# A change to a kernel

A Trainium2 kernel in raw Bass. Each change is traced through the code before it is run; then its result is given, and at the end why.

## The inputs

From the reference program:

~~~python
D_MODEL = 1024
BATCH = 1
SEQ = 1024
DEPTH = 2
N_META = 16
D_MIX = 1024
FOURIER_HEADS = 4
FOURIER_HEAD_DIM = 64
D_FOURIER = FOURIER_HEADS * FOURIER_HEAD_DIM
POOL_WINDOWS = (2, 4, 8, 16)
N_POOL_GROUPS = 4
POOL_GROUP_DIM = 64
D_POOL = N_POOL_GROUPS * POOL_GROUP_DIM
MLA_HEADS = 4
QK_NOPE_DIM = 128
QK_ROPE_DIM = 64
V_HEAD_DIM = 128
D_ATTN = MLA_HEADS * V_HEAD_DIM
Q_LORA_RANK = 384
KV_LORA_RANK = 256
ROPE_THETA = 10000.0
QUERY_BLOCK = 128
NORM_EPS = 1e-6
IN_SIZES = (D_FOURIER, D_FOURIER, D_POOL, D_POOL, Q_LORA_RANK, KV_LORA_RANK, QK_ROPE_DIM, D_ATTN)
D_IN = 2 * D_FOURIER + 2 * D_POOL + Q_LORA_RANK + KV_LORA_RANK + QK_ROPE_DIM + D_ATTN
DEPTH_2 = 1
PLE_DIM = 256
N_BRANCHES = 4
BRANCH_WIDTH = D_MODEL // 4
HEAD_DIM = 64
N_HEADS = BRANCH_WIDTH // HEAD_DIM
S5_GROUP_CH = 16
S5_GROUPS = BRANCH_WIDTH // S5_GROUP_CH
S5_STATE = 64
RWKV_DECAY_LORA = 64
RWKV_AAA_LORA = 64
RWKV_GATE_LORA = 128
D_FF = 4 * D_MODEL
QBLOCK = 128
LN_EPS = 1e-5
def setup_inputs(seed=0):
    out = dict(first_inputs(seed))
    for name, value in second_inputs(seed + 1).items():
        if name != "x":
            out[name + "_2"] = value
    return out
def setup_inputs(seed=0):
    import zlib
    import numpy as np
    out = dict(_drawn_inputs(seed))
    spreads = {}
    factors = {'q_norm_w': 3.501, 'kv_norm_w': 2.747}
    for name, (base, spread) in spreads.items():
        noise = np.random.default_rng([zlib.crc32(name.encode()), seed]).standard_normal(out[name].shape)
        drawn = base * np.exp(spread * noise) if base else spread * noise
        out[name] = __import__('jax').numpy.asarray(drawn.astype(out[name].dtype))
    for name, factor in factors.items():
        out[name] = (out[name] * factor).astype(out[name].dtype)
    return out
~~~

## The kernel

This version passes the check below. Parts that the changes do not touch are left out, as marked.

~~~python
from contextlib import ExitStack, contextmanager
from functools import partial
import math
import numpy as np
import concourse.bass as bass
from concourse import mybir
F32 = mybir.dt.float32
I32 = mybir.dt.int32
FR = mybir.dt.float32r
ACT = mybir.ActivationFunctionType
ALU = mybir.AluOpType
AX = mybir.AxisListType.X
# ... lines 13 to 38 left out
class Core:
    def __init__(self, nc, ctx):
        self.nc = nc
        self.ctx = self.whole = ctx
        self.psum = ctx.enter_context(nc.psum_tensor("psum", [P, 8, 512], F32))
        self.named = {}
        self.phases, self.spent, self.opened = 0, (ExitStack(), []), None
        self.tensors = 0
    def sb(self, name, shape, dt=F32, align=64):
        self.tensors += 1
        over = -(-(-self.nc.sbuf_base // 32) * 32) % align
        if over:
            self.ctx.enter_context(self.nc.sbuf_tensor(f"fill_{self.tensors}", [P, over // 4], F32))
        return self.ctx.enter_context(self.nc.sbuf_tensor(f"{name}_{self.tensors}", shape, dt))
    def pair(self, name, shape):
        align = 2048 if shape[-1] == T2 else 64
        hi, lo = self.sb(name + "_hi", shape, FR, align), self.sb(name + "_lo", shape, FR, align)
        return (lambda k: hi[:, k, :]), (lambda k: lo[:, k, :])
    def place(self, name, shape, at, dt=F32):
        base = -(-self.nc.sbuf_base // 32) * 32
        with self.scope():
            if at > base:
                self.tensors += 1
                self.ctx.enter_context(self.nc.sbuf_tensor(f"fill_{self.tensors}", [P, (at - base) // 4], F32))
# ... lines 63 to 97 left out
class Slots:
    def __init__(self, kept, early):
        self.kept, self.early = kept, early
    def __getitem__(self, key):
        rows, m, cols = key
# ... lines 103 to 105 left out
class Mix:
    def __init__(self, rows, last):
        self.rows, self.last = rows, last
# ... lines 109 to 111 left out
class Weights:
    def __init__(self, core, tiles):
        self.core, self.tiles, self.taken = core, tiles, 0
        split = 2 * KT * P * 4
        self.sums = core.place("w_sum", [P, 2, KT, P], -(-core.nc.sbuf_base // 512) * 512 + 2 * split)
        self.raw = core.sb("w_raw", [P, 2, KT, P], align=512)
        self.hi = core.sb("w_hi", [P, 2, KT, P], FR, 512)
        self.lo = core.sb("w_lo", [P, 2, KT, P], FR, 512)
        self.loaded = [core.sem("w_loaded0"), core.sem("w_loaded1")]
        self.hi_done, self.split_done = core.sem("w_hi_done"), core.sem("w_split_done")
        self.tile_done = core.sem("tile_done")
        self.acc_free = [core.sem("acc_free0"), core.sem("acc_free1")]
# ... lines 124 to 126 left out
    def load(self, sp, g):
        if g < len(self.tiles):
            if g >= 2:
                sp.wait_ge(self.split_done, g - 1)
            sp.dma_start(self.raw[:, g % 2], self.tiles[g]).then_inc(self.loaded[g % 2], 16)
# ... lines 132 to 143 left out
    def product(self, g, k, acc, hi, lo, nch, ch, kt=KT):
        nc = self.core.nc
        for part, (w, x) in enumerate(((self.hi, hi), (self.hi, lo), (self.lo, hi))):
# ... lines 147 to 157 left out
        part = FirstTile(core, g0, acc[g0 % 2], hi, lo, nch, ch, src, x_hi, x_lo)
# ... lines 159 to 212 left out
class FirstTile:
    def __init__(self, core, g, acc, hi, lo, nch, ch, src, x_hi, x_lo):
        self.core, self.g, self.acc, self.hi, self.lo, self.nch, self.ch = core, g, acc, hi, lo, nch, ch
        self.src, self.x_hi, self.x_lo = src, x_hi, x_lo
        self.done = 0
        all_but_last = slice(0, (nch - 1) * ch)
        self.pieces = [(k, slice(0, nch * ch)) for k in range(KT - 1)]
        self.pieces += [(KT - 1, all_but_last), (KT - 1, slice((nch - 1) * ch, nch * ch))]
# ... lines 221 to 242 left out
class ScaledProducts:
    AHEAD = 4
    def __init__(self, core, n, hi, lo, src, scale, nch, ch, r, r_cols, rows, sq, follows):
        self.core, self.n, self.hi, self.lo, self.src, self.scale = core, n, hi, lo, src, scale
        self.nch, self.ch, self.r, self.r_cols = nch, ch, r, r_cols
        self.rows, self.sq = rows, sq
        self.ahead = self.AHEAD if follows else 0
        self.squares = [KT - 1] if follows else list(range(KT))
        self.sums_at = 3 if follows else KT - 1
# ... lines 252 to 257 left out
    def sync(self, sp, up_to=None, first=0):
# ... lines 259 to 300 left out
        self.core.nc.vector.scalar_tensor_tensor(out=self.lo(k), in0=self.src(k), scalar=self.scale(k),
                                                 in1=self.hi(k).bitcast(F32), op0=ALU.mult, op1=ALU.subtract) \
# ... lines 303 to 338 left out
    def vector_tile(self, dve, m, dst, scale=1.0):
# ... lines 340 to 361 left out
        rows = InputRows(core, core.nc.vector, slots, more, row_step, sems[-2:])
# ... lines 363 to 483 left out
class PairedProducts:
    A11, A12, S2, S1, S3, S4, A22 = range(7)
    BANKS = (7, 2, 5, 3, 4, 0, 1, 6)
    U, X, V, W = range(4)
# ... lines 488 to 491 left out
    def __init__(self, core, io, hi, lo):
        self.core, self.io, self.hi, self.lo, self.w = core, io, hi, lo, core.weights
        self.quarters = core.place("pair_rows", [P, 6, CH2], 31680)
        self.other = core.place("pair_w", [P, 2, KT, P], S5Inputs.FIN_AT)
        self.temps = core.place("pair_w_sums", [P, 2, KT // 2, P], 188416)
        t_at = 57344
        self.t_hi = core.place("t_hi", [P, 4, KT // 2, CH2], t_at, FR)
        self.t_lo = core.place("t_lo", [P, 4, KT // 2, CH2], t_at + 16 * KT // 2 * CH2, FR)
        self.t_raw = core.place("t_raw", [P, 4, KT // 2, CH2], t_at + 16 * KT // 2 * CH2)
        self.n = len(PAIRS2)
        self.slots, self.before, last = [], [], {}
        for x in range(7 * self.n):
            s = (x + 2) % 4 if x < 7 * self.n // 2 else (x + 2 - 7 * self.n) % 4
            self.slots.append(s)
            self.before.append(last.get(s))
            last[s] = x
    def begin(self, rows, scale, r, wait_plain, semaphores):
        self.rows, self.scale, self.r, self.wait_plain = rows, scale, r, wait_plain
# ... lines 510 to 539 left out
    def load(self, sp, p):
        for n in range(2):
            sp.dma_start(self.raw(p)[:, n], w_tile(self.io, "w_branches_in")(PAIRS2[p][n])) \
                .then_inc(self.pw_in[p % 2], 16)
    def loaded(self, eng, p):
        eng.wait_ge(self.pw_in[p % 2], 32 * (p // 2 + 1))
    def store(self, sp, p, i, step):
        m = PAIRS2[p][0 if i in (self.X, self.V) else 1]
        cols = slice(0, CH2) if i in (self.X, self.U) else slice(CH2, T2)
        sp.wait_ge(self.step, self.STEPS * p + step)
        sp.dma_start(self.io["proj2"][m][:, cols], self.quarter(p, i)).then_inc(self.stored[(4 * p + i) % 6], 16)
    def all_stored(self, eng):
        uses = 4 * self.n
        for n in range(6):
            eng.wait_ge(self.stored[n], 16 * ((uses - n + 5) // 6))
# ... lines 555 to 565 left out
    def scalar_weight(self, act, x):
        p, j = divmod(x, 7)
        if j in (self.S1, self.S3, self.S2, self.S4):
            act.wait_ge(self.w_sums, 4 * p + (self.S1, self.S3, self.S2, self.S4).index(j) + 1)
        else:
            self.loaded(act, p)
        if self.before[x] is not None:
            act.wait_ge(self.done, self.before[x] + 1)
        self.core.nc.scalar.activation(self.ring(self.w.hi, x), self.source(x), ACT.Copy).then_inc(self.w_hi_done, 1)
    def scalar_copy(self, act, p):
        act.wait_ge(self.done, 7 * p + 1)
# ... lines 577 to 579 left out
    def pool_weight(self, pool, x):
        pool.wait_ge(self.w_hi_done, x + 1)
        self.core.nc.gpsimd.tensor_tensor(self.ring(self.w.lo, x), self.source(x),
                                          self.ring(self.w.hi, x).bitcast(F32), ALU.subtract) \
            .then_inc(self.w_lo_done, 1)
    def bank(self, p, j):
        return self.BANKS[(7 * p + j) % 8]
    def tensor_pair(self, pe, p):
        nc = self.core.nc
        for j in range(7):
            x = 7 * p + j
            pe.wait_ge(self.w_lo_done, x + 1)
# ... lines 592 to 599 left out
            for kk in range(KT // 2):
# ... lines 601 to 603 left out
                if p == 0 and j in (self.S1, self.S3, self.S2, self.A22):
                    pe.wait_ge(self.t_lo_done, 4 * kk + (self.S1, self.S3, self.S2, self.A22).index(j) + 1)
# ... lines 606 to 608 left out
            last.then_inc(self.done, 1)
# ... lines 610 to 627 left out
    def vector_weights(self, dve, p):
        nc, raw, half = self.core.nc, self.raw(p), KT // 2
        if p:
            dve.wait_ge(self.w_lo_done, 7 * (p - 1) + self.S1 + 1)
# ... lines 632 to 638 left out
    def vector_last_weight(self, dve, p):
        raw, half = self.raw(p), KT // 2
        dve.wait_ge(self.w_lo_done, 7 * p + self.A12 + 1)
# ... lines 642 to 644 left out
    def vector_add(self, dve, p, j, dst, src):
        dve.wait_ge(self.done, 7 * p + j + 1)
        self.core.nc.vector.tensor_tensor(self.quarter(p, dst), self.core.psum[:, self.bank(p, j), :],
                                          self.quarter(p, src), ALU.add).then_inc(self.step, 1)
    def vector_scale(self, dve, p, i):
        m = PAIRS2[p][0 if i in (self.X, self.V) else 1]
        cols = slice(META, META + CH2) if i in (self.X, self.U) else slice(META + CH2, META + T2)
        scale = ATT_SCALE if m in range(P_ATT, P_FORGET, 3) else 1.0
        self.core.nc.vector.scalar_tensor_tensor(out=self.quarter(p, i), in0=self.quarter(p, i), scalar=scale, in1=self.r[:, cols],
                                                 op0=ALU.mult, op1=ALU.mult).then_inc(self.step, 1)
    def vector_first(self, dve, p):
        before = self.STEPS * p
# ... lines 657 to 666 left out
        before = self.STEPS * p
# ... lines 668 to 679 left out
def branch_products(core, io, hi, lo, stage, sq, h_all, vecs, r, ones, pairs, s5, coming, comes_first):
# ... lines 681 to 687 left out
    with core.phase(*x.SEMAPHORES, "stored0", "stored1", "h_normed", "h_stored", "next_in", *PairedProducts.SEMAPHORES,
                    *s5.SEMAPHORES) as (block, *sems):
        stored0, stored1, h_normed, h_stored, next_in = sems[n:n + 5]
        n_pair = n + 5 + len(PairedProducts.SEMAPHORES)
        pairs.begin(row, lambda k: vecs[:, k:k + 1], r, lambda eng, n: x.wait_read_out(eng, plain - n), sems[n + 5:n_pair])
        s5.begin(sems[n_pair:])
        ready = comes_first(x, *sems[:n])
        stored = [stored0, stored1]
        g0 = x.g0
        def keep_row(sp, k):
            sp.wait_ge(h_normed, k + 1)
            sp.dma_start(io["h_kept"][k], row(k)).then_inc(h_stored, 16)
        @block.sync
        def _(sp):
# ... lines 702 to 706 left out
            pairs.load(sp, 1)
            sp.wait_ge(w.split_done, g0 + plain)
            pairs.load(sp, 0)
            sp.wait_ge(h_normed, 1)
            s5.sync_parameters(sp, io)
# ... lines 712 to 727 stand in the diff
            sp.wait_ge(next_in, 16 * len(coming))
        @block.gpsimd
        def _(pool):
            for g in range(g0 + 1, g0 + plain):
                w.split(pool, g)
            for n in range(7 * pairs.n):
                pairs.pool_weight(pool, n)
# ... lines 735 to 742 stand in the diff
                x.tensor_tile(pe, m, ones)
            for p in range(pairs.n):
                pairs.tensor_pair(pe, p)
        @block.scalar
        def _(act):
            def store(m):
                x.wait_read_out(act, m)
                act.dma_start(io["proj2"][PLAIN2[m]], stage[:, m % 2, :]).then_inc(stored[m % 2], 16)
            x.scalar_start(act, ready)
            pairs.scalar_rows(act, x.x_lo)
            store(0)
            pairs.scalar_sums(act, 0)
            store(1)
            pairs.scalar_sums(act, 1)
            pairs.scalar_sums(act, 2)
            store(2)
            pairs.scalar_sums(act, 3)
            act.wait_ge(w.tile_done, g0 + plain - 1)
            pairs.scalar_weight(act, 0)
            pairs.scalar_weight(act, 1)
            store(3)
# ... lines 764 to 769 stand in the diff
            for p in range(pairs.n):
# ... lines 771 to 781 stand in the diff
            def tile(m):
                if m >= 2:
                    dve.wait_ge(stored[m % 2], 16 * (m // 2))
# ... lines 785 to 789 left out
            s5.vector(dve)
            def norm_row(k):
                nc.vector.tensor_tensor(row(k), row(k), r[:, META:META + T2], ALU.mult).then_inc(h_normed, 1)
# ... lines 793 to 800 left out
            norm_row(0)
            tile(3)
            norm_row(1)
            norm_row(2)
            tile(4)
            norm_row(3)
            for p in range(pairs.n):
                pairs.vector_last_weight(dve, p)
                if p + 1 == pairs.n:
                    dve.wait_ge(pairs.w_lo_done, 7 * p + pairs.S1 + 1)
                    s5.vector_in(dve, 0)
                pairs.vector_first(dve, p)
                if p + 1 < pairs.n:
# ... lines 814 to 838 stand in the diff
        self.pairs, self.stored_rows, self.h_stored = pairs, stored_rows, h_stored
    def stored(self, eng):
        for b in range(2):
            eng.wait_ge(self.stored_rows[b], 16 * ((len(PLAIN2) + 1 - b) // 2))
        self.pairs.all_stored(eng)
    def h_kept(self, eng):
        eng.wait_ge(self.h_stored, 16 * KT)
    def multiplied(self, eng):
        eng.wait_ge(self.pairs.done, 7 * self.pairs.n)
    def read_out(self, eng):
        eng.wait_ge(self.pairs.step, self.pairs.STEPS * self.pairs.n)
class GateTiles:
    def __init__(self, core, io, hi, lo, r, stage):
        self.core, self.io, self.hi, self.lo, self.r, self.stage = core, io, hi, lo, r, stage
        self.g0 = core.weights.take(N_GATES)
        self.piece = self.half_read = self.half_stored = self.split_next = 0
        self.two = False
        self.first_done, self.first_read = core.sem("gate_first_done"), core.sem("gate_first_read")
        self.stored = [core.sem("gate_stored0"), core.sem("gate_stored1")]
# ... lines 858 to 881 left out
    def vector(self, dve):
# ... lines 883 to 889 left out
        if x >= 2:
            dve.wait_ge(self.stored[c], 16 * t)
# ... lines 892 to 895 left out
    def sync(self, sp, tiles):
        w = self.core.weights
        for t in range(self.half_stored // 2, self.half_stored // 2 + tiles):
# ... lines 899 to 901 left out
            sp.dma_start(self.io["gates_kept"][t, :, 0:CH2], self.stage[:, 0, :]).then_inc(self.stored[0], 16)
            sp.wait_ge(w.acc_free[g % 2], g // 2 + 1)
            sp.dma_start(self.io["gates_kept"][t, :, CH2:], self.stage[:, 1, :]).then_inc(self.stored[1], 16)
# ... lines 905 to 909 left out
def load_rows(core, io, h, ident, ones, vecs, x, *semaphores):
    w = core.weights
    x.begin(semaphores)
    with core.phase(*[f"h_in{k}" for k in range(KT)], "vecs_in", "ident_in") as (block, *sems):
# ... lines 914 to 919 left out
        def _(sp):
# ... lines 921 to 925 left out
            sp.dma_start(ident[:], io["ident"]).then_inc(ident_in, 16)
# ... lines 927 to 1091 left out
class InputRows:
    PAD = 8
    def __init__(self, core, dve, slots, more, row_step, counts_in):
        self.core, self.dve, self.slots, self.row_step, self.counts_in = core, dve, slots, row_step, counts_in
        wide = flat(slots.early[:, CKV:, :])
        width = L1 + 2 * self.PAD
        self.sums = wide[:, 0:width], wide[:, width:2 * width]
        self.counts = wide[:, 2 * width:2 * width + L1], more[:, HALF:HALF + L1]
        self.half = more[:, 0:L1 - HALF]
        self.done = 0
# ... lines 1102 to 1111 left out
        lo, hi = self.PAD - reach, self.PAD + L1 + reach
# ... lines 1113 to 1129 left out
        for rows, win in ((slice(0, 64), b), (slice(64, P), a)):
# ... lines 1131 to 1141 left out
class HeadTensors:
    def __init__(self, core):
        kn0 = core.sb("kn_hi", [P, TP], FR, 32), core.sb("kn_lo", [P, TP], FR, 32)
        kn1 = core.sb("kn_hi", [P, TP], FR, 32), core.sb("kn_lo", [P, TP], FR, 32)
        self.kn_hi, self.kn_lo = (kn0[0], kn1[0]), (kn0[1], kn1[1])
        self.pT_hi, self.pT_lo = (core.sb(name, [HT, NH, CH1], FR) for name in ("pT_hi", "pT_lo"))
        self.v_hi, self.v_lo = core.sb("v_hi", [HT, NH, P], FR), core.sb("v_lo", [HT, NH, P], FR)
        self.qn_hi, self.qn_lo, self.qr_both = (core.sb(name, [P, 2, CH1], FR, 32)
                                                for name in ("qn_hi", "qn_lo", "qr_both"))
        self.small = core.sb("softmax_small", [P, 4, 2], align=32)
        self.prob = [core.sb("prob", [HT, TP], align=32) for b in range(2)]
        self.qa, self.qb = (core.sb(name, [64, CH1], align=32) for name in ("rope_cos", "rope_sin"))
        self.kr_hi, self.kr_lo = core.sb("kr_hi", [P, TP], FR, 32), core.sb("kr_lo", [P, TP], FR, 32)
def latent_heads(core, io, layer, slots, mix, rope, wqk, ident, tensors, first_tile):
# ... lines 1156 to 1179 left out
    with core.phase("pads_set", "wqk_in2", "wqk_in3", "job_done", "job_hi", "job_saved", "qr_step",
# ... lines 1181 to 1262 left out
        def _(act):
            for s in steps:
# ... lines 1265 to 1271 left out
                for job in head_jobs(s):
# ... lines 1273 to 1283 left out
                    if kind == "v":
                        nc.scalar.activation(v_hi[:, v_tiles(c), :], v_bank(j, c), ACT.Copy).then_inc(job_hi, 1)
# ... lines 1286 to 1296 left out
                if 1 <= s <= tiles:
# ... lines 1298 to 1301 left out
                    nc.scalar.activation(pT_hi[:, :, x % 3 * HT:(x % 3 + 1) * HT].rearrange("p (b t) n -> p b t n", b=3),
                                         turned, ACT.Copy).then_inc(turned_hi, 1)
# ... lines 1304 to 1363 left out
def shape_tables():
# ... lines 1365 to 1382 left out
    return {k_: np.ascontiguousarray(v.astype(f32)) for k_, v in dict(
        rope=rope, dft_head=dft_head, dft_time=dft_time, inv_count=inv_count,
        ident=np.eye(P)).items()}
# ... lines 1386 to 1404 left out
        rows = slice(64 * (g % 2), 64 * (g % 2) + 64)
# ... lines 1406 to 1419 left out
ATT_SCALE = 64 ** -0.5
# ... lines 1421 to 1430 left out
NCH = T2 // SC
# ... lines 1432 to 1434 left out
KSPAD = NCH // 2
def chain(eng, sem):
    done = [0]
    def link(ins):
        done[0] += 1
        ins.then_inc(sem, 1)
        eng.wait_ge(sem, done[0])
# ... lines 1442 to 1444 left out
def second_block(core, io, h_all, h_life, ones, ident, final_w, r, comes_first):
    nc = core.nc
    with core.scope():
        vecs = core.sb("vecs2", [P, int(V_END)])
        right = ExitStack()
# ... lines 1450 to 1456 stand in the diff
                stage, last_sq = core.sb("stage", [P, 2, T2]), core.sb("last_square", [P, TP])
                ended = branch_products(core, io, hi, lo, stage, last_sq[:], h_all, final_w, r, ones, pairs, s5,
                                        [(vecs[:], io["vec2"])], comes_first)
            h_life.close()
            ybr = right.enter_context(nc.sbuf_tensor("branches", [P, KT, T2], F32, side="right"))
# ... lines 1462 to 1464 left out
            with core.scope():
                s5_branch(core, io, gates, masks, vecs, ybr, s5, ended, ident, [(masks[:], io["masks"])])
# ... lines 1467 to 1472 left out
        output_and_mlp(core, io, gates, ybr, r, vecs, ones, ident)
class GatedBranches:
    def __init__(self, core, io, gates, ybr, y_hi, y_lo, ring, tmp, rows, hi, lo, x_lo):
        self.core, self.io, self.gates, self.ybr, self.y_hi, self.y_lo = core, io, gates, ybr, y_hi, y_lo
        self.ring, self.tmp, self.rows, self.hi, self.lo, self.x_lo = ring, tmp, rows, hi, lo, x_lo
        self.g0 = core.weights.take(KT)
# ... lines 1479 to 1489 left out
    def make(self):
        core, nc, w, io = self.core, self.core.nc, self.core.weights, self.io
        ybr, y_hi, y_lo, ring, tmp, rows = self.ybr, self.y_hi, self.y_lo, self.ring, self.tmp, self.rows
        with core.phase("gate_in0", "gate_in1", "gate_in2", "gate_in3", "y_hi", "y_lo", "values_done", "opened",
# ... lines 1494 to 1498 left out
            def _(sp):
                for m in range(N_GATES):
                    for b in range(2):
                        sp.wait_ge(self.gates.stored[b], 16 * (m + 1))
# ... lines 1503 to 1529 left out
            def _(act):
                def split(k):
                    nc.scalar.activation(y_hi[:, k, :], ybr[:, k, :], ACT.Copy).then_inc(y_hi_done, 1)
                def high(j, n=3, cols=slice(0, T2)):
                    act.wait_ge(added, 3 * j + n)
                    nc.scalar.activation(self.hi(j)[:, cols], rows(j)[:, cols], ACT.Copy).then_inc(merged_hi, 1)
# ... lines 1536 to 1548 left out
            def _(dve):
# ... lines 1550 to 1557 left out
                for b in range(2):
                    dve.wait_ge(self.gates.stored[b], 16 * N_GATES)
# ... lines 1560 to 1591 left out
def w_tile(io, name, first=0):
    def get(m):
        return io[name][bass.ds(m + first, 1)].rearrange("a p k n -> (a p) k n")
# ... lines 1595 to 2132 left out
def rwkv_chunks(core, gates, masks, raw, xs, mids, state, ybr, rows_kept):
# ... lines 2134 to 2172 left out
    with core.phase("c_zeroed", "c_diff", "c_exp", "c_scaled", "c_padded", "c_T", "c_Tsaved", "c_gram", "c_gsaved",
# ... lines 2174 to 2225 left out
        def _(dve):
            link = chain(dve, dve_step)
            def scale(h, i):
# ... lines 2229 to 2250 left out
            for c in range(-1, count + 1):
                f = c + 1
                X, XT = inv[:, f % 2, 0], inv[:, f % 2, 1]
                for n in range(1, LEVELS):
# ... lines 2255 to 2280 left out
                    if f < count and n == 3:
                        nc.vector.tensor_tensor(X, four(M_IDENT), X, ALU.subtract).then_inc(first_ready, 1)
# ... lines 2283 to 2314 left out
        def _(pe):
            def grams(c, i):
                pads = padded[:, (0, 0, 1, 0, 1)[i]]
# ... lines 2318 to 2401 left out
            for c in range(-1, count + 1):
                X, XT = inv[:, c % 2, 0], inv[:, c % 2, 1]
                f = c + 1
                for n in range(1, LEVELS):
                    if 0 <= c < count:
                        pe.wait_ge(level_ready, 6 * c + n)
                        for g in range(2):
# ... lines 2409 to 2412 left out
                            for e in range(2):
                                hd = 2 * g + e
                                last = nc.tensor.matmul(psum[:, g, e * P:(e + 1) * P], level(n)[:, hd, :],
                                                        X[:, hd, :], start=True, stop=True)
# ... lines 2417 to 2434 left out
                    if f < count and n <= 3:
                        start(f, n - 1)
                    if f < count and 4 <= n <= 5:
# ... lines 2438 to 2445 stand in the diff
        self.pw = self.home("s5_powers", [P, 2, SC + 1, 8])
        self.aw = self.home("s5_shift_powers", [P, 3, 7, 8])
        self.bb = self.home("s5_bbar", [P, 3, 8, S5_CH])
        self.at = self.SHORT_AT
        self.par = self.home("s5_par", [P, 3, 8])
        self.bc = self.home("s5_bc", [P, 4, 8, S5_CH])
        self.tmp = self.home("s5_tmp", [P, 16, 8])
        self.rnd = self.home("s5_round", [P, 8], I32)
        self.products = self.home("s5_products", [P, 2, 4 * 8])
        self.at = self.LATE_AT
        self.u = self.home("s5_u", [P, 2, T2])
        self.ug = self.home("s5_ug", [P, S5_G, NCH])
        self.kt = self.home("s5_scan_tmp", [P, 2, 2, T2])
        self.hout = self.home("s5_out", [P, 2, S5_G, (SC + 1) * S5_CH])
        self.glu = self.home("s5_glu", [P, 2, 2, P])
        self.scratch = core.place("s5_in_products", [P, 2, CH2], 188416)
    def home(self, name, shape, dt=F32):
        at = self.at
        self.at += -(-4 * math.prod(shape[1:]) // 64) * 64
        return self.core.place(name, shape, at, dt)
    SEMAPHORES = ("s5_dve", "s5_exp", "s5_ang", "s5_sin", "s5_par_in", "s5_bc_in", "s5_u_in",
                  "s5_out_made", "s5_out_cleared")
    def begin(self, semaphores):
        (self.stepped, self.exp_ready, self.ang_ready, self.sin_ready, self.par_in, self.bc_in,
         self.u_in, self.out_made, self.out_cleared) = semaphores
# ... lines 2471 to 2473 left out
    def load_rows(self, act, io):
        for m in range(2):
            act.dma_start(self.u[:, m, :], io["proj2"][P_S5 + m]).then_inc(self.u_in, 16)
            for i in range(SC):
                act.dma_start(self.ug[S5_CH * i:S5_CH * (i + 1), 8 * m:8 * m + 8, :],
                             io["proj2"][P_S5 + m].rearrange("(g c) (i n) -> i c g n", g=8, i=SC)[i]) \
# ... lines 2480 to 2485 stand in the diff
    def scalar_angle(self, act):
        nc, tmp = self.core.nc, self.tmp
        act.wait_ge(self.ang_ready, 1)
        nc.scalar.activation(tmp[:, 1, :], tmp[:, 1, :], ACT.Exp).then_inc(self.exp_ready, 1)
        nc.scalar.activation(tmp[:, 4, :], tmp[:, 2, :], ACT.Sin).then_inc(self.sin_ready, 1)
        nc.scalar.activation(tmp[:, 5, :], tmp[:, 2, :], ACT.Sin, scale=0.5).then_inc(self.sin_ready, 1)
# ... lines 2492 to 2509 left out
    def vector_angle(self, dve):
        nc, tt, ts, link, rnd = self.core.nc, self.tt, self.ts, self.link, self.rnd
        lre, lim = self.par[:, 0, :], self.par[:, 1, :]
        dt, mag, ang, turns, t1 = (self.tmp[:, i, :] for i in (0, 1, 2, 3, 10))
        PI = 3.1415925
        dve.wait_ge(self.exp_ready, 1)
        tt(mag, lre, dt, ALU.mult)
        tt(ang, lim, dt, ALU.mult)
        ts(turns, ang, 1.0 / (2 * np.pi), None, ALU.mult)
        link(nc.vector.tensor_copy(rnd[:], turns))
        link(nc.vector.tensor_copy(turns, rnd[:]))
        for part in (6.28125, 0.0019350051879882812, 3.0199159819999247e-07):
            ts(t1, turns, part, None, ALU.mult)
            tt(ang, ang, t1, ALU.subtract)
        link(nc.vector.tensor_scalar(ang, ang, PI, -PI, ALU.min, ALU.max))
        nc.vector.tensor_copy(t1, ang).then_inc(self.ang_ready, 1)
    def vector_coefficients(self, dve, part):
        nc, tt, ts, link, pw, bb, bc = self.core.nc, self.tt, self.ts, self.link, self.pw, self.bb, self.bc
        lre, lim = self.par[:, 0, :], self.par[:, 1, :]
        (_, mag, _, _, sn, sh, den, nr, fre, fim, t1, t2, _, rdn, _, _) = (self.tmp[:, i, :] for i in range(16))
        lbr, lbi = pw[:, 0, 1, :], pw[:, 1, 1, :]
        if part == 0:
            dve.wait_ge(self.sin_ready, 2)
            dve.wait_ge(self.exp_ready, 2)
            tt(t1, sh, sh, ALU.mult)
            ts(t1, t1, -2.0, 1.0, ALU.mult, ALU.add)
            tt(lbr, mag, t1, ALU.mult)
            tt(lbi, mag, sn, ALU.mult)
            tt(t1, lre, lre, ALU.mult)
            tt(t2, lim, lim, ALU.mult)
            tt(den, t1, t2, ALU.add)
            link(nc.vector.reciprocal(rdn, den))
            ts(nr, lbr, 1.0, None, ALU.subtract)
        if part == 1:
            tt(t1, nr, lre, ALU.mult)
            tt(t2, lbi, lim, ALU.mult)
            tt(t1, t1, t2, ALU.add)
            tt(fre, t1, rdn, ALU.mult)
            tt(t1, lbi, lre, ALU.mult)
            tt(t2, nr, lim, ALU.mult)
            tt(t1, t1, t2, ALU.subtract)
            tt(fim, t1, rdn, ALU.mult)
        def wide(ap):
            return ap.unsqueeze(2).broadcast_to([P, 8, S5_CH])
        if part == 2:
            dve.wait_ge(self.bc_in, 16)
            tt(bb[:, 0], wide(fre), bc[:, 0], ALU.mult)
            tt(bb[:, 2], wide(fim), bc[:, 1], ALU.mult)
            tt(bb[:, 0], bb[:, 0], bb[:, 2], ALU.subtract)
            tt(bb[:, 1], wide(fre), bc[:, 1], ALU.mult)
            tt(bb[:, 2], wide(fim), bc[:, 0], ALU.mult)
            tt(bb[:, 1], bb[:, 1], bb[:, 2], ALU.add)
    def vector_powers(self, dve, n):
# ... lines 2563 to 2566 left out
        some, last = slice(1, n + 1), [pw[:, q, n, :].unsqueeze(1).broadcast_to([P, n, 8]) for q in range(2)]
# ... lines 2568 to 2571 left out
    def vector_shift_powers(self, dve, which):
        nc, link, pw, aw = self.core.nc, self.link, self.pw, self.aw
        t1, t2 = self.tmp[:, 10, :], self.tmp[:, 11, :]
        if which[0] == 1:
            link(nc.vector.tensor_copy(aw[:, 0:2, 0, :], pw[:, :, SC, :]))
        for n in which:
            p = self.cmul(None, aw[:, 1, n, :], aw[:, 0, n - 1, :], aw[:, 1, n - 1, :], aw[:, 0, n - 1, :],
                          aw[:, 1, n - 1, :], t1, t2)
            link(nc.vector.tensor_copy(aw[:, 0, n, :], p))
# ... lines 2581 to 2587 stand in the diff
    def vector_out(self, dve, n0, n1, part):
        nc, tt, link, pw, bc, kt, hout = self.core.nc, self.tt, self.link, self.pw, self.bc, self.kt, self.hout
        w = n1 - n0
        def powers(q):
            return pw[:, q, n0:n1, :].rearrange("p n t -> p t n").unsqueeze(3).broadcast_to([P, 8, w, S5_CH])
        def coeff(i):
            return bc[:, i].unsqueeze(2).broadcast_to([P, 8, w, S5_CH])
# ... lines 2595 to 2598 left out
        for e in range(2):
            rows = slice(64 * e, 64 * e + 64)
            dst = hout[rows, part].rearrange("p (t e) n -> p t e n", e=2)[:, :, e, n0 * S5_CH:n1 * S5_CH]
# ... lines 2602 to 2622 left out
def s5_branch(core, io, gates, masks, vecs, ybr, inputs, ended, ident, coming):
# ... lines 2624 to 2626 left out
    toe = core.sb("s5_toeplitz", [P, S5_G, P])
# ... lines 2628 to 2630 left out
    ks = [ybr[:, 2 + 3 * n:5 + 3 * n, :].rearrange("p a t -> p (a t)")
          .rearrange("p (q t n) -> p q t n", q=2, t=8) for n in range(2)]
    gates.two = True
    (g_saved, l_saved, dve_step, toe_in, rest_in) = s5_states(core, io, gates, ident, x, finT, toe, ks, ended,
                                                               [(glu[:], io["s5_glu_w"])] + coming)
    ug, hout = x.ug, x.hout
# ... lines 2637 to 2642 left out
    with core.phase("yg_done", "yg_saved", "y_out0", "y_out1", "y_in0", "y_in1", "ys_saved", "gelu_ready", "glu_done", "glu_ready",
# ... lines 2644 to 2666 left out
        def _(pe):
            pe.wait_ge(g_saved, 4)
            pe.wait_ge(l_saved, 4)
            pe.wait_ge(toe_in, 16 * SC)
            pe.wait_ge(dve_step, 2 * 16 * SHIFTS)
# ... lines 2672 to 2681 left out
            pe.wait_ge(rest_in, 32)
# ... lines 2683 to 2690 left out
        def _(act):
            for q in range(4):
                act.wait_ge(yg_done, q + 1)
                nc.scalar.activation(yg[:, 4 * q:4 * q + 4, :].rearrange("p g n -> p (g n)"), core.psum[:, q, :],
                                     ACT.Copy).then_inc(yg_saved, 1)
# ... lines 2696 to 2715 left out
            for _half in range(3):
                gates.vector(dve)
def s5_states(core, io, gates, ident, x, finT, toe, ks, ended, coming):
    nc = core.nc
# ... lines 2720 to 2727 stand in the diff
        def _(sp):
            ended.stored(sp)
            ended.h_kept(sp)
            gates.sync(sp, 1)
# ... lines 2732 to 2738 stand in the diff
                             toe_row[:, :, 0:P - S5_CH * i]).then_inc(toe_in, 16)
# ... lines 2740 to 2750 stand in the diff
            gates.tensor(pe, 2 * KT)
            ended.read_out(pe)
            for q in range(4):
                if q >= 2:
                    pe.wait_ge(fT_saved, q - 1)
                for n in range(4):
                    last = nc.tensor.transpose(core.psum[:, 2 + q % 2, n * P:(n + 1) * P],
                                               fin[:, q // 2, 4 * (q % 2) + n, :], ident[:])
                last.then_inc(fT, 1)
            x.wait_rows(pe)
            for part in range(2):
                pe.wait_ge(fT_saved, 2 * part + 2)
                for t in range(8):
                    for e in range(2):
                        last = nc.tensor.matmul(
                            core.psum[64 * e:64 * e + 64, 2 * part + t // 4, (t % 4) * P:(t % 4 + 1) * P],
# ... lines 2767 to 2772 stand in the diff
                for g in range(4 * q, 4 * q + 4):
                    dst = core.psum[0:S5_CH, g_bank(q), (g % 4) * P:(g % 4 + 1) * P]
                    nc.tensor.matmul(dst, bb[:, 0, g // 2, :], hout[:, 0, g, 0:P], start=True, stop=False)
                    last = nc.tensor.matmul(dst, bb[:, 1, g // 2, :], hout[:, 1, g, 0:P], start=False, stop=True)
                last.then_inc(g_done, 1)
# ... lines 2778 to 2783 stand in the diff
                                     core.psum[:, 2 + q % 2, :], ACT.Copy).then_inc(fT_saved, 1)
            for part in range(2):
                act.wait_ge(l_done, part + 1)
                for a in range(2):
# ... lines 2788 to 2793 stand in the diff
                                     core.psum[0:S5_CH, g_bank(q), :], ACT.Copy).then_inc(g_saved, 1)
        @block.vector
        def _(dve):
            done = [0]
            def shifted(dst, part, x, factor, add, t):
                if done[0] >= 16:
                    dve.wait_ge(dve_step, done[0] - 15)
                nc.vector.scalar_tensor_tensor(out=dst[:, part, t, KSPAD:], in0=x, scalar=factor[:, t:t + 1], in1=add,
                                               op0=ALU.mult, op1=ALU.add).then_inc(dve_step, 1)
                done[0] += 1
                if done[0] > 20 and done[0] % 12 == 8:
                    gates.vector(dve)
            x.vector_outs(dve)
# ... lines 2807 to 2813 stand in the diff
                back = slice(KSPAD - d, KSPAD + NCH - d)
                for part in range(2):
                    for t in range(8):
                        shifted(dst, part, src[:, 0, t, back], aw[:, part, n], src[:, part, t, KSPAD:], t)
                for part in range(2):
                    for t in range(8):
                        shifted(dst, part, src[:, 1, t, back], aw[:, 2 - 2 * part, n], dst[:, part, t, KSPAD:], t)
            gates.vector(dve)
    return g_saved, l_saved, dve_step, toe_in, rest_in
def output_and_mlp(core, io, gates, ybr, r, vecs, ones, ident):
# ... lines 2824 to 2870 left out
def output_halves(core, io, block, branches, h_tiles, h_in, hi, lo, merged_lo, kept, norms, mlp):
# ... lines 2872 to 2874 left out
    with core.phase("other_done", "other_free", "swept", "swept_free") as (block, other_done, other_free, swept, swept_free):
# ... lines 2876 to 2886 left out
        def _(sp):
            w.load(sp, g0 + 2)
            sp.wait_ge(w.tile_done, branches.g0 + KT)
            for k in range(KT):
                sp.dma_start(h_tiles[:, k, :], io["h_kept"][k]).then_inc(h_in[2 * k // KT], 16)
# ... lines 2892 to 3074 left out
class HalfNorm:
# ... lines 3076 to 3079 left out
    def __init__(self, core, half, tiles, rows, small, bank, g, b, out, ones, ident, semaphores):
        self.core, self.half, self.tiles, self.sm, self.bank = core, half, tiles, small, bank
        self.heads, self.rows, self.squares = rows
        self.g, self.b, self.out, self.ones, self.ident = g, b, out, ones, ident
        (self.early, self.c_summed, self.c_ready, self.shifted, self.late_shifted, self.squared, self.late, self.sq_added,
         self.summed, self.small, self.root, self.diag, self.spread, self.scaled, self.subtracted, self.ready, *rest) = semaphores
        if out is not None:
            self.sq_late, self.copied, self.subtracted_pool, self.stored = rest
# ... lines 3088 to 3100 left out
    def center(self, act, tiles=KT // 2, bank=None):
        act.wait_ge(self.c_summed, 1)
        bank = self.bank if bank is None else bank
        self.core.nc.scalar.activation(self.row(self.CENTER), self.core.psum[:, bank:bank + 1, :], ACT.Copy,
                                       scale=1.0 / (tiles * P)).then_inc(self.c_ready, 1)
# ... lines 3106 to 3181 left out
        self.core.nc.scalar.activation(self.x(k), self.x(k), ACT.Identity, bias=self.b(k), scale=self.g(k)) \
            .then_inc(self.ready, 1)
    def store(self, sp, order):
        for n, k in enumerate(order):
            sp.wait_ge(self.ready, n + 1)
            cols = slice(self.half * CH2, (self.half + 1) * CH2)
            sp.dma_start(self.out[:, k, cols], self.tiles[:, k, cols]).then_inc(self.stored, 16)
class BlockMlp:
# ... lines 3190 to 3198 left out
    def __init__(self, core, io, x, x_hi, x_lo, hidden, total, r, values, firsts, norms, semaphores):
        self.core, self.io, self.x, self.x_hi, self.x_lo, self.hidden = core, io, x, x_hi, x_lo, hidden
# ... lines 3201 to 3223 left out
        self.ended = {double[4]: e for e, double in enumerate(self.doubles) if double[4] is not None}
        act_ops = {0: (2, 1, 1, 0, 0, 0, 0), 1: (0,) * 7}
        dve_ops = {0: (0, 1, 1, 2, 1, 2, 1), 1: (2, 2, 2, 2, 1, 2, 1)}
        self.act_ops, self.dve_ops, self.banks, self.before, latest = [0], [0], [], [], {4: None, 0: None, 2: None}
# ... lines 3228 to 3273 left out
    def load(self, sp, j):
        io, w = self.io, self.core.weights
# ... lines 3276 to 3319 left out
        return self.slot(self.core.weights.sums, j) if self.where(j)[2] in self.SUMS else self.raw[j % 3][:, 0:4]
# ... lines 3321 to 3348 left out
    def wait_term(self, eng, n, u, block):
# ... lines 3350 to 3352 left out
        if i >= 7:
            done = 2 * ((i - 7) % 2) + u + 1
# ... lines 3355 to 3370 left out
    def part_sum(self, dve, n, u):
        q = self.product_of(n)
        if self.SIGNS[q]:
            for block in self.TERMS[q]:
                self.wait_term(dve, n, u, block)
            done = self.pieces(n) - 2 + u
# ... lines 3377 to 3427 left out
        hi, lo = self.quarter(self.x_hi, n), self.quarter(self.x_lo, n)
# ... lines 3429 to 3449 left out
    def keep(self, act, e, below, c, scale=1.0):
        self.double_done(act, e)
        self.core.nc.scalar.activation(self.first_part(e, below, c), self.bank_pair(e), ACT.Copy, scale=scale) \
# ... lines 3453 to 3456 left out
        part = self.first_part(e, below, c)
# ... lines 3458 to 3460 left out
        part = self.total_part(e, below, c)
# ... lines 3462 to 3479 left out
        nc, core, w = self.core.nc, self.core, self.core.weights
        before, after = self.firsts
# ... lines 3482 to 3916 left out
def build(nc, io):
    with ExitStack() as ctx:
        core = Core(nc, ctx)
        h_life = ExitStack()
        h = h_life.enter_context(nc.sbuf_tensor("h", [P, KT, TP], F32, side="right"))
        ident = core.sb("ident", [P, P])
# ... lines 3923 to 3929 left out
        core.weights = Weights(core, tiles)
        with core.scope():
            second_block(core, io, h, h_life, ones, ident, *first_block(core, io, h, ident, ones))
def kernel(**inputs):
# ... lines 3934 to 3943 left out
    io = {k[3:]: nc.dram_tensor(k, v.shape, F32, kind="ExternalInput").ap() for k, v in arrays.items()}
# ... lines 3945 to 3947 left out
    io["h_kept"] = nc.dram_tensor("h_kept", (KT, P, T2), F32, kind="Internal").ap()
# ... lines 3949 to 3955 left out
~~~

## The check

Each version is built for the chip and then run in the instruction-level simulator with its race detector on. The run must end, and the outputs must be finite and agree with the reference within bounds. A version can fail by a data race, a semaphore race, a deadlock, NaN or inf, wrong values, a read of memory that it has not written, or a refusal by the build. The simulator fills memory that was never written with NaN and refuses most reads of bytes that still belong to an earlier tile. The race detector takes semaphore waits and drains, with what follows from them, as order. Queue order serves between TensorE's matmuls and transposes, except in the row-tile case below; on another engine it does not order a compute instruction's write after an earlier compute instruction's read, whatever the distance. It also counts as data races, when nothing orders them, two engines on one PSUM bank and 32-partition quadrant, reads included; two matmuls from different row tiles of one tiling mode into one bank and quadrant; and two Pool instructions in which different Q7 cores both read or both write the same 16 partitions, the cores being counted from each operand's start partition. A wait on an engine's compute instruction covers its earlier compute instructions. Most reads of SBUF or PSUM bytes last written under another tensor's name are refused, padding included.

## Change 1, to the kernel above

~~~diff
--- before.py
+++ after.py
@@ -712,16 +712,16 @@
             for k in range(4):
                 keep_row(sp, k)
             for p in range(pairs.n):
-                pairs.store(sp, p, pairs.X, 3)
-                sp.wait_ge(pairs.w_lo_done, 7 * (p + 1))
-                if p + 2 < pairs.n:
-                    pairs.load(sp, p + 2)
                 if p == pairs.n - 1:
+                    sp.wait_ge(pairs.w_lo_done, 7 * (p + 1))
                     w.load(sp, g0 + plain)
                     w.load(sp, g0 + plain + 1)
-                if p in (1, 3):
-                    keep_row(sp, p + 3)
-                    keep_row(sp, p + 4)
+                pairs.store(sp, p, pairs.X, 3)
+                if p + 2 < pairs.n:
+                    sp.wait_ge(pairs.w_lo_done, 7 * (p + 1))
+                    pairs.load(sp, p + 2)
+                for k in {2: (4, 5), 5: (6,), 6: (7,)}.get(p, ()):
+                    keep_row(sp, k)
                 pairs.store(sp, p, pairs.W, 7)
                 pairs.store(sp, p, pairs.V, 9)
                 pairs.store(sp, p, pairs.U, 11)
@@ -735,8 +735,6 @@
             pool.wait_ge(pairs.done, max(n for n in range(7 * pairs.n)
                                          if pairs.slots[n] // 2 == (g0 + plain) % 2) + 1)
             w.split(pool, g0 + plain)
-            pool.wait_ge(pairs.done, 7 * (pairs.n - 1) + pairs.S3 + 1)
-            nc.gpsimd.memset(s5.hout[:], 0.0).then_inc(s5.out_cleared, 1)
         @block.tensor
         def _(pe):
             for m in range(plain):
@@ -764,6 +762,7 @@
             act.wait_ge(w.tile_done, g0 + plain)
             pairs.scalar_weight(act, 2)
             pairs.scalar_weight(act, 3)
+            s5.scalar_step(act)
             store(4)
             for b in range(2):
                 act.wait_ge(stored[b], 16 * ((plain + 1 - b) // 2))
@@ -771,11 +770,10 @@
                 pairs.scalar_copy(act, p)
                 for n in range(7 * p + 4, min(7 * p + 11, 7 * pairs.n)):
                     pairs.scalar_weight(act, n)
-                if p == 0:
-                    s5.scalar_step(act)
-                if p == 2:
+                if p == 1:
                     s5.scalar_angle(act)
             act.wait_ge(pairs.done, 7 * (pairs.n - 1) + pairs.S3 + 1)
+            s5.scalar_clear(act)
             s5.load_rows(act, io)
         @block.vector
         def _(dve):
@@ -814,25 +812,29 @@
                     pairs.vector_weights(dve, p + 1)
                 else:
                     s5.vector_in(dve, 1)
-                    s5.vector_shift_powers(dve, (5, 6))
                 pairs.vector_second(dve, p)
-                if p in (0, 2):
-                    norm_row(p + 4)
-                    norm_row(p + 5)
+                if p == 0:
+                    s5.vector_angle(dve)
                 if p == 1:
-                    s5.vector_angle(dve)
+                    norm_row(4)
+                    norm_row(5)
+                if p == 2:
+                    s5.vector_coefficients(dve, 0)
+                    s5.vector_coefficients(dve, 1)
                 if p == 3:
-                    s5.vector_coefficients(dve, 0)
-                if p == 4:
-                    s5.vector_coefficients(dve, 1)
-                if p == 5:
                     s5.vector_coefficients(dve, 2)
                     s5.vector_powers(dve, 1)
-                if p == 6:
+                if p == 4:
                     s5.vector_powers(dve, 2)
                     s5.vector_powers(dve, 4)
+                    norm_row(6)
+                if p == 5:
+                    s5.vector_shift_powers(dve, (1, 2))
+                    norm_row(7)
+                if p == 6:
+                    s5.vector_shift_powers(dve, (3, 4))
                 if p == 7:
-                    s5.vector_shift_powers(dve, (1, 2, 3, 4))
+                    s5.vector_shift_powers(dve, (5, 6))
     return BranchesEnded(pairs, stored, h_stored)
 class BranchesEnded:
     def __init__(self, pairs, stored_rows, h_stored):
@@ -1450,7 +1452,7 @@
         with core.scope():
             h_at = 122880
             hi, lo = (rows_of(core.place("h2", [P, KT, T2], h_at + n * 4 * KT * T2, FR)) for n in range(2))
-            pairs, s5 = PairedProducts(core, io, hi, lo), S5Inputs(core)
+            pairs, s5 = PairedProducts(core, io, hi, lo), S5Inputs(core, ident)
             together = ExitStack()
             together.enter_context(core.phase())
             with core.scope():
@@ -2438,8 +2440,8 @@
                         start(f, 2 * n - 4)
 class S5Inputs:
     FIN_AT, SMALL_AT, LATE_AT, SHORT_AT = 44032, 52224, 57344, 192512
-    def __init__(self, core):
-        self.core = core
+    def __init__(self, core, ident):
+        self.core, self.ident = core, ident
         self.at = self.FIN_AT
         self.fin = self.home("s5_in", [P, 2, 8, P])
         assert self.at == self.SMALL_AT
@@ -2480,6 +2482,13 @@
                     .then_inc(self.u_in, 16)
     def wait_rows(self, eng):
         eng.wait_ge(self.u_in, 16 * 2 * (SC + 1))
+    def scalar_clear(self, act):
+        for e in range(2):
+            rows = slice(64 * e, 64 * e + 64)
+            for part in range(2):
+                out = self.hout[rows, part].rearrange("p (t e) n -> p t e n", e=2)[:, :, 1 - e, :]
+                self.core.nc.scalar.activation(out, self.ident[rows, 0:1].unsqueeze(2).broadcast_to(out.shape), ACT.Copy,
+                                               scale=0.0).then_inc(self.out_cleared, 1)
     def scalar_step(self, act):
         act.wait_ge(self.par_in, 16)
         self.core.nc.scalar.activation(self.tmp[:, 0, :], self.par[:, 2, :], ACT.Exp).then_inc(self.exp_ready, 1)
@@ -2581,7 +2590,6 @@
         if which[-1] == 6:
             link(nc.vector.tensor_scalar(aw[:, 2], aw[:, 1], -1.0, None, ALU.mult))
     def vector_outs(self, dve):
-        dve.wait_ge(self.out_cleared, 1)
         for n0, n1 in ((0, SC), (SC, SC + 1)):
             for part in range(2):
                 self.vector_out(dve, n0, n1, part)
@@ -2720,8 +2728,8 @@
     fin, ug, bb, hout, kt, aw = x.fin, x.ug, x.bb, x.hout, x.kt, x.aw
     toe_row = kt.rearrange("p a b n -> p (a b n)")[0:S5_CH, 0:S5_G * P].rearrange("p (g n) -> p g n", g=S5_G)
     with core.phase("f_T", "f_Tsaved", "g_done", "g_saved", "toe_in", "l_done", "l_saved", "k_dve", "rest_in",
-                    "cleared") as \
-            (block, fT, fT_saved, g_done, g_saved, toe_in, l_done, l_saved, dve_step, rest_in, cleared):
+                    "cleared", "toe_cleared") as \
+            (block, fT, fT_saved, g_done, g_saved, toe_in, l_done, l_saved, dve_step, rest_in, cleared, toe_cleared):
         def g_bank(q):
             return (4, 5, 0, 1)[q]
         @block.sync
@@ -2732,7 +2740,7 @@
             sp.wait_ge(x.out_made, 1)
             for dst, source in coming:
                 sp.dma_start(dst, source).then_inc(rest_in, 16)
-            sp.wait_ge(cleared, 1)
+            sp.wait_ge(toe_cleared, 1)
             sp.wait_ge(g_saved, 4)
             for i in range(SC):
                 sp.dma_start(toe[S5_CH * i:S5_CH * (i + 1), :, S5_CH * i:P],
@@ -2740,11 +2748,7 @@
             gates.sync(sp, 9)
         @block.gpsimd
         def _(pool):
-            ended.stored(pool)
-            ended.h_kept(pool)
-            nc.gpsimd.memset(toe[:], 0.0).then_inc(cleared, 1)
-            for n in range(2):
-                nc.gpsimd.memset(ks[n][:, :, :, 0:KSPAD], 0.0).then_inc(cleared, 1)
+            ended.multiplied(pool)
             gates.gpsimd(pool, 10)
         @block.tensor
         def _(pe):
@@ -2767,6 +2771,7 @@
                             finT[:, part, t, 64 * e:64 * e + 64], ug[:, 2 * t + e, :], start=True, stop=True)
                 last.then_inc(l_done, 1)
             pe.wait_ge(x.out_made, 1)
+            pe.wait_ge(x.out_cleared, 4)
             for q in range(4):
                 if q == 2:
                     pe.wait_ge(l_saved, 2)
@@ -2778,6 +2783,12 @@
             gates.tensor(pe, 18 * KT)
         @block.scalar
         def _(act):
+            ended.stored(act)
+            ended.h_kept(act)
+            for n in range(2):
+                pads = ks[n][:, :, :, 0:KSPAD].rearrange("p q t n -> p (q t) n")
+                nc.scalar.activation(pads, ident[:, 0:1].unsqueeze(2).broadcast_to(pads.shape), ACT.Copy, scale=0.0) \
+                    .then_inc(cleared, 1)
             for q in range(4):
                 act.wait_ge(fT, q + 1)
                 nc.scalar.activation(finT[:, q // 2, 4 * (q % 2):4 * (q % 2) + 4, :].rearrange("p t n -> p (t n)"),
@@ -2788,6 +2799,8 @@
                     nc.scalar.activation(ks[0][:, part, :, KSPAD:].rearrange("p (a t) n -> p a t n", a=2)[:, a],
                                          core.psum[:, 2 * part + a, :].rearrange("p (t n) -> p t n", t=4), ACT.Copy) \
                         .then_inc(l_saved, 1)
+            nc.scalar.activation(toe[:], ident[:, 0:1].unsqueeze(2).broadcast_to(toe.shape), ACT.Copy, scale=0.0) \
+                .then_inc(toe_cleared, 1)
             for q in range(4):
                 act.wait_ge(g_done, q + 1)
                 nc.scalar.activation(toe_row[:, 4 * q:4 * q + 4, :].rearrange("p g n -> p (g n)"),
@@ -2807,7 +2820,7 @@
             ended.stored(dve)
             for _half in range(2):
                 gates.vector(dve)
-            dve.wait_ge(cleared, 3)
+            dve.wait_ge(cleared, 2)
             dve.wait_ge(l_saved, 4)
             for n in range(SHIFTS):
                 src, dst, d = ks[n % 2], ks[1 - n % 2], 1 << n
~~~

### Trace

1. Hunks in order.
 - SP loop: at p = 7 the `w_lo_done` wait and two `w.load` calls precede the X store; `keep_row` 4,5 go to p=2, 6 to p=5, 7 to p=6.
 - Pool: the `hout` memset and its `done` wait go.
 - ACT: `scalar_step` moves before `store(4)`, `scalar_angle` to p=1; `scalar_clear` is added before `load_rows`.
 - DVE: `norm_row` and S5 steps redistributed over p.
 - `S5Inputs` takes `ident`; `scalar_clear` writes half of `hout`, `out_cleared` +1 four times.
 - `vector_outs` loses its wait; PE gains `out_cleared` ≥ 4.
 - `s5_states`: `toe_cleared` added; Pool memsets replaced by ACT zeroing of `ks` pads and `toe`; Pool waits `ended.multiplied`; DVE waits `cleared` ≥ 2.

2. SP at p = 7: can waiting for `w_lo_done` 56 before the X store stall? Weight x=55 needs ACT weight 55, which waits `done` for its ring slot's previous user: slot (55+2-56)%4=1, last x=51, so `done` 52, that is p=7, j=2. DVE quarters for p=7 are numbers 28 to 31 modulo 6, reusing 22 to 25 (V and W of p=5, U and X of p=6), all stored by SP earlier. The X store of p=7 gates nothing upstream. For p=0..5 the load still follows `w_lo_done` 7(p+1); at p=6 nothing is loaded, so its dropped wait guards nothing. The two `w.load` calls still follow `w_lo_done` 56, hence every raw-weight read by Pool. No cycle.

3. Kept rows: does SP wait for a row that DVE makes only after a store SP has not issued? Rows 4,5 are normed after `vector_second` of p=1; SP waits for them at p=2 after X of p=2. Row 6 is normed at DVE p=4, kept at SP p=5; row 7 at p=5, kept at p=6. Each norm precedes in DVE order the X that SP has already waited for. `h_normed` counts still run 1 to 8 in row order, so `wait_ge(h_normed, k + 1)` names the right row. `h_stored` still totals 128.

4. `scalar_step` early: `act.wait_ge(self.par_in, 16)`. SP sends parameters after `h_normed` 1, DVE's `norm_row(0)`. ACT's `store(3)` already waits for DVE's `tile(3)`, which follows `norm_row(0)`. SP's preceding printed wait, `split_done` g0+plain, does not need ACT's later work on the printed lines. No cycle. The earlier tenant of `tmp` is not printed; `par` and `bc` just before it are filled after the same `h_normed` 1.

5. `vector_angle` at DVE p=0 needs `exp_ready` 1, from `scalar_step`, before the pair loop: met. ACT's `scalar_angle` sits after weights 11 to 17. Weight 12 is S4 of p=1, from `vector_last_weight(1)`, which comes after `vector_angle` on DVE: no wait back to ACT's angle. Weights 14 to 17 need sums of p=2 from DVE p=1, also independent of the sine. `vector_coefficients(0)` at DVE p=2 wants `sin_ready` 2 and `exp_ready` 2; `vector_second(2)` needs products to 21, so weights 18 to 20, which ACT issues after its angle. Met.

6. Dependence chain of S5 values: coefficients 0,1 at p=2; part 2 and powers(1) at p=3; powers 2 and 4 at p=4 (pw up to 8); shift (1,2) at p=5 copies `pw[:, :, SC, :]` with SC 8; (3,4) at p=6; (5,6) at p=7 with the negation. Each n reads n-1 made before. `aw`, `pw`, `bb` are complete before `s5_states`.

7. `hout` coverage. For e=0, ACT clears rows 0..63 at e-index 1; for e=1, rows 64..127 at e-index 0. `vector_out` writes `[:, :, e, ...]` of rows 64e. Together every head, row and column is written: PE's `hout[:, 0, g, 0:P]` with g=2t+e meets DVE rows on one side and zeros on the other. PE waits `out_made` 1 and `out_cleared` 4 (2×2 increments). DVE and ACT writes are unordered but touch different bytes. The passing version left Pool pad memsets and ACT `KSPAD:` copies of `ks[0]` unordered, similarly interleaved, so disjoint strides are told apart.

8. Does clearing hit live `t_lo`? With T2=1024, P=128, S5_CH=16, SC=8: `u` 57344, `ug` 65536, `kt` 73728, `hout` 90112 to 108544; `t_lo` 90112 to 122880. ACT clears after `done` 49+4+1, the same count that guarded the full Pool memset of those bytes. DVE lost its wait in `vector_outs`: it writes `kt` and `hout` only after `vector_second(7)`, which on the step counts (U at 11) consumes the products of p=7. Its exact waits are left out; `U` cannot be complete without the last product.

9. Operands. `ident[rows, 0:1].unsqueeze(2)` is [64,1,1], broadcast to [64,8,144]; pads [128,1,1] to [128,16,64], where (q t) merges since 3·1024 = 2·8·192; toe [128,16,128]. Fp32 SBUF on ACT, partitions starting equally at 0 or 64. The Trainium skill's ScalarE page gives out = func(scale·in + bias), so finite identity entries times 0.0 give 0. `ident` was DMA-loaded at the start and used by transposes ahead of many ACT waits on PE. Legal and written.

10. `s5_states`: ACT waits `ended.stored` and `ended.h_kept` before touching `ybr` bytes of the former rows; the old Pool did the same. SP's stores do not need this ACT block. ACT then does transposes, `l_saved` 4, toe, `g_saved`. DVE's pad reads follow `cleared` 2, both increments from ACT in order. SP's toe DMAs follow `toe_cleared` and `g_saved` 4, so zeroes land first. PE's product needs `toe_in`. No ring: toe zeroing waits only for `l_done`, which PE produces before `out_cleared`.

11. Pool: formerly ordered by `ended.stored`; now `done` 56 releases the ring slots for `gates.gpsimd`, and its body is left out. Splits write ring slots whose readers are the PE products, counted in `done`; raw arrival has its own `loaded` semaphores. Nothing printed needs the stores.

12. Forecast: no fault established. Riskiest access is ACT's half clear of `hout` beside DVE's unordered writes; complementary e indices and PE's `pe.wait_ge(x.out_cleared, 4)` close it. Residual doubt rests on unseen `gates.gpsimd` and the tenant of `tmp`.

Verdict before the run: it passes the check (chance of passing: 83 in 100).

### Result

The version passed the check. It also gave the right result on a Trainium2 chip.

## Why change 1 passed

A near version failed with a data race:

~~~text
RaceCondition: Single-core race (core 0)
WRITE(w_hi_6) without proper synchronization with prior op READ(w_hi_6) which is PE instruction #7595, but this WRITE is only synchronized with PE instructions through #7593.
Prior Instruction I-11710 :  PE Matmult out=[dt.float32@psum_set:[[4096, 128], [1, 512]]] in=[dt.float32r@h2_84_set+4608:[[8192, 128], [1, 512]], dt.float32r@w_hi_6_set:[[2048, 128], [1, 128]]] start_tensor_calc=False stop_tensor_calc=False tile_size=(128, 128) tile_position=(0, 0) 
Current Instruction I-12822 :  PL TensorCopy wait:S[tile_done]>=57 out=[dt.float32r@w_hi_6_set:[[2048, 128], [1, 1024]]] in=[dt.float32@w_raw_5_set:[[2048, 128], [1, 1024]]]  update:S[w_hi_done]++1
~~~

From that version to this one:

~~~diff
--- before.py
+++ after.py
@@ -2749,4 +2749,5 @@
         @block.gpsimd
         def _(pool):
+            ended.multiplied(pool)
             gates.gpsimd(pool, 10)
         @block.tensor
~~~

The most fragile spot is Pool's first work in `s5_states`. The old block began with `ended.stored(pool)` and `ended.h_kept(pool)`; with the memsets gone those waits go too, and the new `ended.multiplied(pool)` stands in. It waits `self.pairs.done` for N = `7 * self.pairs.n`, so every paired product has read its weights before `gates.gpsimd(pool, 10)` splits into the same `w_hi`.

The near version lacks exactly that line. Its message has a Pool TensorCopy, with `tile_done` ≥ 57 as its printed wait, writing `w_hi` while synchronized with PE only through #7593, and the matmul that reads it is #7595. Both start at offset 0. Slot 0's last user is x = N-2, since (N-2+2-N)%4 = 0; that is S4 of the last pair, likely the matmul named.

The remaining Pool wait takes the maximum over one half of the ring: N-2 for slots 2 and 3, N for slots 0 and 1. The failing write is in the first half, so the earlier split likely used the second and its wait ended at N-2, leaving x = N-2 and N-1 uncovered. The removed memset wait, `7 * (pairs.n - 1) + pairs.S3 + 1` = N-2, would not have covered them either.

The deciding rule comes from the check and the message: Pool needs a semaphore wait that covers the PE reads before it overwrites them.

The trace in hindsight. The forecast was right. Step 11 decided it: the full count of `done` releases the ring slots before `gates.gpsimd`, the hazard that the near version meets. Step 12 nevertheless named the `hout` half clear as riskiest, which the near version's fault does not touch. Steps 1, 2, 8 and 11 take `pairs.n` as 8, which is not printed and cannot hold: the passing version ran `vector_shift_powers(dve, (5, 6))` in the last pair before `vector_second`, and made powers (1, 2, 3, 4) after `vector_second` of p = 7, so p = 7 is not the last pair. Their counts (52, 54, 56) and pair numbers are therefore off, but their arguments hold with the last pair in place of p = 7. Step 5 is also wrong that weights 14 and 15 need sums: they are A11 and A12 of p = 2 and wait for `loaded`, and only 16 and 17 wait for `w_sums`; its conclusion stands. Steps 4, 8 and 11 rested on left-out lines: the tenant of `tmp`, DVE's exact waits, and the body of `gates.gpsimd`. The pass settles those doubts for the simulator, and the chip's result was also right.

To carry over. When memsets leave a Pool block together with their waits, check what those waits also ordered for the next Pool writes: here, the last PE reads of a weight ring that two phases share.
